# A change to a kernel

A Trainium2 kernel in Tile for eight cores. Each change is traced through the code before it is run; then its result is given, and at the end why.

## The inputs

From the reference program:

~~~python
D_MODEL = 2048
BATCH = 1
SEQ = 256
DEPTH = 2
N_MIXERS = 2
N_MOBA = (DEPTH + 1) // 2
N_RET = DEPTH // 2
MOBA_HEAD_DIM = 128
MOBA_HEADS = D_MODEL // MOBA_HEAD_DIM
MOBA_BLOCK = 256
MOBA_TOPK = 3
MOBA_Q_CHUNK = 32
ROPE_THETA = 10000.0
RET_HEADS = max(4, D_MODEL // 256)
RET_QK_DIM = D_MODEL // RET_HEADS
RET_V_DIM = 2 * D_MODEL // RET_HEADS
RET_CHUNK = 256
GN_EPS = 1e-5
FFN_DIM = 256 * ((8 * D_MODEL // 3 + 255) // 256)
CONV_WIDTH = 3
LN_EPS = 1e-5
DEEPNORM_ALPHA = (2 * DEPTH) ** 0.25
DEEPNORM_BETA = (8 * DEPTH) ** -0.25
PAD_MULT = math.lcm(MOBA_BLOCK, RET_CHUNK, MOBA_Q_CHUNK)
kernel_name = "moba_retnet_convffn_deepnorm_hybrid"
_drawn_inputs = setup_float32
def setup_float32(seed: int = 0) -> dict:
    key = jax.random.key(0)
    ks = jax.random.split(key, 14)
    D, F = D_MODEL, FFN_DIM
    nrm = lambda k, shape, scale: jax.random.normal(k, shape, jnp.float32) * scale
    return {
        "x": nrm(ks[0], (BATCH, SEQ, D), 1.0),
        "moba_wqkv": nrm(ks[1], (N_MOBA, D, 3 * D), D ** -0.5),
        "moba_wo": nrm(ks[2], (N_MOBA, D, D), D ** -0.5 * DEEPNORM_BETA),
        "ret_wq": nrm(ks[3], (N_RET, D, RET_HEADS * RET_QK_DIM), D ** -0.5),
        "ret_wk": nrm(ks[4], (N_RET, D, RET_HEADS * RET_QK_DIM), D ** -0.5),
        "ret_wv": nrm(ks[5], (N_RET, D, RET_HEADS * RET_V_DIM), D ** -0.5),
        "ret_wg": nrm(ks[6], (N_RET, D, RET_HEADS * RET_V_DIM), D ** -0.5),
        "ret_wo": nrm(ks[7], (N_RET, RET_HEADS * RET_V_DIM, D),
                      (RET_HEADS * RET_V_DIM) ** -0.5 * DEEPNORM_BETA),
        "ffn_w_in": nrm(ks[8], (DEPTH, D, 2 * F), D ** -0.5),
        "ffn_conv_w": nrm(ks[9], (DEPTH, CONV_WIDTH, 2 * F), CONV_WIDTH ** -0.5),
        "ffn_conv_b": nrm(ks[10], (DEPTH, 2 * F), 0.01),
        "ffn_w_out": nrm(ks[11], (DEPTH, F, D), F ** -0.5 * DEEPNORM_BETA),
        "ln_g": 1.0 + nrm(ks[12], (DEPTH, 2, D), 0.02),
        "ln_b": nrm(ks[13], (DEPTH, 2, D), 0.02),
    }
def setup_float32(seed=0):
    import zlib
    import numpy as np
    out = dict(_drawn_inputs(seed))
    spreads = {}
    factors = {'ffn_conv_b': 8.0}
    for name, (base, spread) in spreads.items():
        noise = np.random.default_rng([zlib.crc32(name.encode()), seed]).standard_normal(out[name].shape)
        drawn = base * np.exp(spread * noise) if base else spread * noise
        out[name] = __import__('jax').numpy.asarray(drawn.astype(out[name].dtype))
    for name, factor in factors.items():
        out[name] = (out[name] * factor).astype(out[name].dtype)
    return out
def setup_inputs():
    return {k: jnp.asarray(v).astype(jnp.bfloat16) for k, v in setup_float32(0).items()}
~~~

## The kernel

This version passes the check below.

~~~python
import ml_dtypes
import numpy as np
from concourse import mybir
import concourse.bass as bass
BF = mybir.dt.bfloat16
F32 = mybir.dt.float32
ACTF = mybir.ActivationFunctionType
ALU = mybir.AluOpType
AX = mybir.AxisListType
GROUPS = [list(range(8))]
D = 2048
FFN = 5632
FC = FFN // 8
ALPHA = 4.0 ** 0.25
NEG = -1.0e30
def input_shard_spec():
    s = ("core_a", "core_b", "hbm")
    return {
        "moba_wo": (None, s, None),
        "ret_wq": (None, None, s),
        "ret_wk": (None, None, s),
        "ret_wv": (None, None, s),
        "ret_wg": (None, None, s),
        "ret_wo": (None, s, None),
        "ffn_w_out": (None, s, None),
    }
def _tables():
    pos = np.arange(256, dtype=np.float32)
    invm = np.float32(10000.0) ** (-np.arange(0, 128, 2, dtype=np.float32) / np.float32(128))
    am = (pos[:, None] * invm[None, :]).astype(np.float32).T
    cm, sm = np.cos(am), np.sin(am)
    cos_m = np.concatenate([cm, cm], 0)
    sin_m = np.concatenate([-sm, sm], 0)
    invr = np.float32(10000.0) ** (-np.arange(0, 256, 2, dtype=np.float32) / np.float32(256))
    ar = (pos[:, None] * invr[None, :]).astype(np.float32).T
    rope = np.stack([cos_m, sin_m, np.cos(ar), np.sin(ar)], 1).astype(np.float32)
    i = np.arange(128)
    mask = np.where(i[None, :] <= i[:, None], 0.0, NEG).astype(np.float32)
    tok = (((i[:, None] % 32) // 8) == (np.arange(32)[None, :] // 8)).astype(np.float32) / 2048.0
    misc = np.concatenate([mask, tok], 1).astype(np.float32)
    ident = np.eye(128).astype(ml_dtypes.bfloat16)
    lg = np.log1p(-np.exp2(-5.0 - np.arange(8, dtype=np.float32))).astype(np.float32)
    n = np.arange(256, dtype=np.float32)
    m = np.arange(128, dtype=np.float32)
    diff = n[None, :] - m[:, None]
    dec = np.where(diff[None] >= 0, np.exp(np.maximum(diff, 0.0)[None] * lg[:, None, None]), 0.0)
    dec = (dec / 16.0).astype(np.float32).reshape(8 * 128, 256)
    return rope, misc, dec, ident
def kernel(tc, ins, outs):
    nc = tc.nc
    x = ins["x"]
    out = outs[0]
    rope_np, misc_np, dec_np, id_np = _tables()
    rope_d = nc.inline_tensor(rope_np)
    misc_d = nc.inline_tensor(misc_np)
    dec_d = nc.inline_tensor(dec_np)
    id_d = nc.inline_tensor(id_np)
    pid = nc.sync.partition_id()
    sync_dep = mybir.DependencyInfo(mybir.DependencyClass.Sync, mybir.DependencyReason.DATA)
    from contextlib import ExitStack
    es = ExitStack()
    with es:
        cst = es.enter_context(tc.sbuf_pool(name="cst", bufs=1))
        wp = es.enter_context(tc.sbuf_pool(name="wp", bufs=1))
        wk = es.enter_context(tc.sbuf_pool(name="wk", bufs=2))
        ex = es.enter_context(tc.sbuf_pool(name="ex", bufs=2))
        ps1 = es.enter_context(tc.psum_pool(name="ps1", bufs=3))
        ps3 = es.enter_context(tc.psum_pool(name="ps3", bufs=3))
        psm = es.enter_context(tc.psum_pool(name="psm", bufs=2))
        chain = []
        lim = [800 * 1024]
        def load(dst, src, small=False):
            i = nc.sync.dma_start(out=dst, in_=src)
            if small:
                return i
            size = 2
            for n in dst.shape:
                size *= n
            tot = size
            for prev, sz in reversed(chain):
                tot += sz
                if tot > lim[0]:
                    tc.add_manual_dep(i.ins, prev.ins.name, sync_dep, reason="dma throttle")
                    break
            chain.append((i, size))
            return i
        xn = [ex.tile([128, D], BF, name=f"xn{h}", tag="b4", bufs=6) for h in range(2)]
        misc = cst.tile([128, 160], F32, name="misc")
        ident = cst.tile([128, 128], BF, name="ident")
        rope = cst.tile([128, 4, 256], F32, name="rope")
        dec = cst.tile([128, 256], F32, name="dec")
        nc.scalar.dma_start(out=ident[:], in_=id_d[:])
        load(xn[0][:, 0:1024], x[0, 0:128, 0:1024])
        nc.scalar.dma_start(out=misc[:], in_=misc_d[:])
        load(xn[0][:, 1024:2048], x[0, 0:128, 1024:2048])
        def w4(name, tag="w4"):
            return wp.tile([128, 2048], BF, name=name, tag=tag, bufs=12 if tag == "w4" else 6)
        def load_rows(ap, name, rows, cols, dyn=None, tag="w4"):
            per = 2048 // cols
            tiles = []
            for k0 in range(0, rows // 128, per):
                t = w4(f"{name}{k0}", tag)
                tv = t[:].rearrange("p (k c) -> p k c", k=per)
                csl = slice(0, cols) if dyn is None else bass.ds(dyn, cols)
                if per > 1:
                    hp = per // 2 if dyn is not None else per // 4
                    for j in range(per // hp):
                        r0 = (k0 + j * hp) * 128
                        load(tv[:, j * hp:(j + 1) * hp, :], ap[r0:r0 + hp * 128, csl].rearrange("(k p) c -> p k c", p=128))
                else:
                    for j in range(4):
                        load(tv[:, 0, j * 512:(j + 1) * 512], ap[k0 * 128:(k0 + 1) * 128, j * 512:(j + 1) * 512])
                tiles.append(tv)
            def acc(k, c0, c1):
                return tiles[k // per][:, k % per, c0:c1]
            return acc
        wqkv = ins["moba_wqkv"][0]
        aq = load_rows(wqkv, "mq", D, 256, pid * 256)
        nc.scalar.dma_start(out=rope[:, 0:2, 0:128], in_=rope_d[:, 0:2, 0:128])
        load(xn[1][:, 0:1024], x[0, 128:256, 0:1024])
        load(xn[1][:, 1024:2048], x[0, 128:256, 1024:2048])
        ak = load_rows(wqkv, "mk", D, 256, pid * 256 + 2048)
        av = load_rows(wqkv, "mv", D, 256, pid * 256 + 4096)
        load(rope[:, 0:2, 128:256], rope_d[:, 0:2, 128:256], small=True)
        awo = load_rows(ins["moba_wo"][0], "mo", 256, 2048)
        hown = []
        for h in range(2):
            t = wk.tile([128, 256], BF, name=f"xo{h}", tag=f"lnhb{h}")
            load(t[:], x[0, bass.ds(pid * 16 + h * 128, 16), :].rearrange("t (c f) -> (t c) f", c=8), small=True)
            hown.append(t)
        lnt = {}
        def load_ln(i, j):
            for nm in ("g", "b"):
                t = cst.tile([128, 256], BF, name=f"ln{nm}{i}{j}", tag=f"ln{nm}", bufs=4)
                src = ins["ln_" + nm][i, j, :].rearrange("(c f) -> c f", c=8).unsqueeze(0).broadcast_to([16, 8, 256])
                load(t[:], src, small=True)
                lnt[(nm, i, j)] = t
        load_ln(0, 0)
        def load_conv(l):
            st = cst.tile([4, 2, FC], BF, name=f"cst{l}", tag="cstage")
            cw = ins["ffn_conv_w"][l].rearrange("q (g f) -> q g f", g=2)
            cb = ins["ffn_conv_b"][l].rearrange("(g f) -> g f", g=2)
            load(st[0:3, :, :], cw[:, :, bass.ds(pid * FC, FC)], small=True)
            load(st[3:4, :, :], cb[:, bass.ds(pid * FC, FC)].unsqueeze(0), small=True)
            return st
        cstage = [load_conv(0), None]
        SPL = [(0, 384), (384, 704)]
        def load_ffn(l):
            wi = ins["ffn_w_in"][l]
            tiles = {}
            for ci, (c0, c1) in enumerate(SPL):
                w = c1 - c0
                for kk in range(0, 16, 4):
                    for gi in range(2):
                        t = wp.tile([128, 4, w], BF, name=f"wi{l}_{ci}_{kk}_{gi}", tag=f"wi{ci}", bufs=8)
                        for q in range(0, 4, 2):
                            r0 = (kk + q) * 128
                            load(t[:, q:q + 2, :], wi[r0:r0 + 256, bass.ds(pid * FC + gi * FFN + c0, w)].rearrange("(k p) c -> p k c", p=128))
                        tiles[(ci, kk // 4, gi)] = t
            return tiles
        def load_wout(l):
            wo = ins["ffn_w_out"][l]
            ts = []
            for k in range(6):
                n = 128 if k < 5 else 64
                t = wp.tile([128, 2048], BF, name=f"wo{l}_{k}", tag="wo", bufs=6)
                for j in range(4):
                    load(t[0:n, j * 512:(j + 1) * 512], wo[k * 128:k * 128 + n, j * 512:(j + 1) * 512])
                ts.append(t)
            return ts
        wi0 = load_ffn(0)
        lim[0] = 900 * 1024
        wo0 = load_wout(0)
        load_ln(0, 1)
        load(rope[:, 2:4, :], rope_d[:, 2:4, :])
        load(dec[:], dec_d[bass.ds(pid * 128, 128), :], small=True)
        rq = load_rows(ins["ret_wq"][0], "rq", D, 256)
        rk = load_rows(ins["ret_wk"][0], "rk", D, 256)
        rv = load_rows(ins["ret_wv"][0], "rv", D, 512)
        rg = load_rows(ins["ret_wg"][0], "rg", D, 512)
        load_ln(1, 0)
        cstage[1] = load_conv(1)
        load_ln(1, 1)
        rwo = load_rows(ins["ret_wo"][0], "ro", 512, 2048, tag="wo")
        wi1 = load_ffn(1)
        wo1 = load_wout(1)
        mask = misc[:, 0:128]
        tokm = misc[:, 128:160]
        nhalf = cst.tile([128, 1], F32, name="nhalf")
        nc.gpsimd.memset(nhalf[:], -0.5)
        def conv_consts(l):
            p = psm.tile([128, 11, 4], BF, name="cps", tag="m")
            st = cstage[l]
            for gi in range(2):
                for i in range(5):
                    nc.tensor.transpose(p[:, gi * 5 + i, :], st[0:4, gi, i * 128:(i + 1) * 128], ident[0:4, 0:4])
                nc.tensor.transpose(p[gi * 64:gi * 64 + 64, 10, :], st[0:4, gi, 640:704], ident[0:4, 0:4])
            t = cst.tile([128, 11, 4], F32, name=f"cw{l}")
            nc.vector.tensor_copy(t[:], p[:])
            return t
        xT = [ex.tile([128, 16, 128], BF, name=f"xT{h}", tag="b4", bufs=6) for h in range(2)]
        def make_xT(h):
            for g in range(0, 16, 8):
                p = psm.tile([128, 8, 128], BF, name="xtp", tag="m")
                for k in range(8):
                    nc.tensor.transpose(p[:, k, :], xn[h][:, (g + k) * 128:(g + k + 1) * 128], ident[:])
                nc.vector.tensor_copy(xT[h][:, g:g + 4, :], p[:, 0:4, :])
                nc.scalar.copy(xT[h][:, g + 4:g + 8, :], p[:, 4:8, :])
        def reduce_scatter(part):
            m = ex.tile([128, 256], BF, name="rsm")
            with tc.collective(replica_groups=GROUPS, shared_outs=[m[:]], shared_ins=[part[:]], sems=1) as cc:
                (r,) = cc.sems
                n = cc.remote_dma_broadcast_einops(
                    m[:], part[:], remote_sem=r, reduce="R (S t) (c f) -> S (t c) f", op=ALU.add,
                    sizes={"S": 8, "t": 16, "c": 8, "f": 256})
                cc.wait_inc(r, n, acquire=[m[:]], acquire_for_writing=[part[:]])
            return m
        def all_gather(src, dst, pat, sizes=None):
            with tc.collective(replica_groups=GROUPS, shared_outs=[dst], sems=1) as cc:
                (r,) = cc.sems
                n = cc.remote_dma_broadcast_einops(dst, src, remote_sem=r, repeat=pat, sizes=sizes)
                cc.wait_inc(r, n, acquire=[dst])
        def exchange(i, j, h, mode, box):
            m = reduce_scatter(box["part", h])
            yield
            if mode == "out":
                dst = ex.tile([128, 2048], BF, name="fin", tag="b4", bufs=6)
                pat, sizes = "R (t c) f -> S (R t) (c f)", {"R": 8, "t": 16, "c": 8, "f": 256}
            else:
                dst = ex.tile([128, 8, 256], BF, name=f"hT{h}", tag="b4", bufs=6)
                pat, sizes = "R p f -> S p R f", None
            with tc.collective(replica_groups=GROUPS, shared_outs=[dst[:]], sems=1) as cc:
                (r,) = cc.sems
                s = wk.tile([128, 2], F32, name="lns")
                z = wk.tile([128, 2, 32], F32, name="lnz")
                y = wk.tile([128, 256], F32, name="lny")
                nc.vector.scalar_tensor_tensor(y[:], hown[h][:], ALPHA, m[:], op0=ALU.mult, op1=ALU.add, accum_out=s[:, 0:1])
                sq = wk.tile([128, 256], BF, name="lnsq")
                nc.scalar.activation(sq[:], y[:], ACTF.Square, accum_out=s[:, 1:2])
                nc.vector.tensor_scalar(z[:, 0, :], tokm, s[:, 0:1], None, op0=ALU.mult)
                nc.vector.tensor_scalar(z[:, 1, :], tokm, s[:, 1:2], 1e-5 / 32, op0=ALU.mult, op1=ALU.add)
                zt = wk.tile([128, 2, 32], F32, name="lnzt")
                nc.vector.transpose(zt[:].rearrange("p a b -> p (a b)"), z[:].rearrange("p a b -> p (a b)"))
                rr = wk.tile([128, 2], F32, name="lnrr")
                nc.vector.tensor_reduce(rr[:], zt[:], axis=AX.X, op=ALU.add)
                v = wk.tile([128, 1], F32, name="lnv")
                nc.vector.scalar_tensor_tensor(v[:], rr[:, 0:1], rr[:, 0:1], rr[:, 1:2], op0=ALU.mult, op1=ALU.subtract)
                nc.vector.tensor_scalar(v[:], v[:], -1.0, 1e-5, op0=ALU.mult, op1=ALU.max)
                rs = wk.tile([128, 1], F32, name="lnr")
                nc.gpsimd.tensor_tensor(rs[:], v[:], nhalf[:], op=ALU.pow)
                n1 = wk.tile([128, 256], F32, name="lnn")
                nc.vector.scalar_tensor_tensor(n1[:], y[:], rr[:, 0:1], lnt[("g", i, j)][:], op0=ALU.subtract, op1=ALU.mult)
                yield
                hb = wk.tile([128, 256], BF, name="lnhb", tag=f"lnhb{h}")
                nc.vector.scalar_tensor_tensor(hb[:], n1[:], rs[:], lnt[("b", i, j)][:], op0=ALU.mult, op1=ALU.add)
                hown[h] = hb
                if mode == "out":
                    src = hb
                else:
                    yield
                    p = psm.tile([128, 2, 16, 8], BF, name="lntp", tag="m")
                    for s2 in range(2):
                        nc.tensor.transpose(p[:, s2].rearrange("p t c -> p (t c)"), hb[:, s2 * 128:(s2 + 1) * 128], ident[:])
                    src = wk.tile([128, 256], BF, name="lnhs")
                    if mode == "k":
                        ov = src[:].rearrange("p (c s t) -> p s t c", c=8, s=2)
                    else:
                        ov = src[:].rearrange("p (t c s) -> p s t c", c=8, s=2)
                    nc.vector.tensor_copy(ov, p[:])
                n = cc.remote_dma_broadcast_einops(dst[:], src[:], remote_sem=r, repeat=pat, sizes=sizes)
                cc.wait_inc(r, n, acquire=[dst[:]])
            if mode == "out":
                nc.sync.dma_start(out=out[0, h * 128:(h + 1) * 128, :], in_=dst[:])
                return
            box["hT", h] = (hT_k if mode == "k" else hT_t)(dst)
            yield
        def hT_k(dst):
            v = dst[:].rearrange("p r (k t) -> p r k t", k=16)
            return lambda k: v[:, :, k, :]
        def hT_t(dst):
            v = dst[:].rearrange("p r (t k) -> p (r t) k", k=16)
            return lambda k: v[:, :, k]
        def out_proj(h, lhs, rhs, early, late, box):
            part = ex.tile([128, 2048], BF, name="part", tag="b4", bufs=6)
            ks = early + late
            ps = [ps3.tile([128, 512], F32, name="p3") for _ in range(2)]
            def mm(c, p, k):
                nc.tensor.matmul(p[:], lhs(k), rhs(k, c * 512, (c + 1) * 512), start=(k == ks[0]), stop=(k == ks[-1]))
            def evac(c, p):
                if c % 2 == 0:
                    nc.scalar.copy(part[:, c * 512:(c + 1) * 512], p[:])
                else:
                    nc.vector.tensor_copy(part[:, c * 512:(c + 1) * 512], p[:])
            for c in range(2):
                for k in early:
                    mm(c, ps[c], k)
            yield
            for k in late[:-1]:
                for c in range(2):
                    mm(c, ps[c], k)
            for c in range(2):
                mm(c, ps[c], ks[-1])
                evac(c, ps[c])
            for c in range(2, 4):
                p = ps3.tile([128, 512], F32, name="p3")
                for k in ks:
                    mm(c, p, k)
                evac(c, p)
                yield
            box["part", h] = part
        qkT, vt, att = {}, {}, {}
        def moba_qk(h, part, j0=0, j1=32):
            acc = (aq, ak)[part]
            if j0 == 0:
                att["pq", h, part] = ps1.tile([128, 2, 128], F32, name="pqk", tag="s1")
            pq = att["pq", h, part]
            for j in range(j0, j1):
                ti, k = divmod(j, 16)
                nc.tensor.matmul(pq[:, ti, :], acc(k, ti * 128, ti * 128 + 128), xT[h][:, k, :], start=(k == 0), stop=(k == 15))
            if j1 < 32:
                return
            tsl = slice(h * 128, h * 128 + 128)
            cosb = rope[:, 0, tsl].unsqueeze(1).broadcast_to([128, 2, 128])
            sinb = rope[:, 1, tsl].unsqueeze(1).broadcast_to([128, 2, 128])
            sw = wk.tile([128, 2, 128], F32, name="mosw", bufs=2)
            nc.scalar.copy(sw[0:64], pq[64:128])
            nc.scalar.copy(sw[64:128], pq[0:64])
            m1 = wk.tile([128, 2, 128], F32, name="mom1", bufs=2)
            nc.vector.tensor_tensor(m1[:], pq[:], cosb, op=ALU.mult)
            nc.vector.tensor_tensor(sw[:], sw[:], sinb, op=ALU.mult)
            qk = cst.tile([128, 2, 128], BF, name=f"moqk{h}{part}")
            nc.vector.tensor_tensor(qk[:], m1[:], sw[:], op=ALU.add)
            qkT[h, part] = qk
        def moba_v(h, k0, k1):
            if k0 == 0:
                att["pv", h] = ps1.tile([128, 256], F32, name="pv", tag="s1")
            pv = att["pv", h]
            for k in range(k0, k1):
                nc.tensor.matmul(pv[:], xT[h][:, k, :], av(k, 0, 256), start=(k == 0), stop=(k == 15))
            if k1 == 16:
                t = cst.tile([128, 256], BF, name=f"mov{h}")
                nc.scalar.copy(t[:], pv[:])
                vt[h] = t
        def moba_scores(h):
            nk = h + 1
            p = psm.tile([128, 2, 2, 128], F32, name="scps", tag="m")
            for hd in range(2):
                for kb in range(nk):
                    nc.tensor.matmul(p[:, hd, kb, :], qkT[h, 0][:, hd, :], qkT[kb, 1][:, hd, :], start=True, stop=True)
            sc = wk.tile([128, 2, 2, 128], F32, name="sc", bufs=2)
            mb = mask.unsqueeze(1).broadcast_to([128, 2, 128])
            if h == 1:
                nc.scalar.copy(sc[:, :, 0, :], p[:, :, 0, :])
            nc.vector.tensor_tensor(sc[:, :, h, :], p[:, :, h, :], mb, op=ALU.add)
            mx = wk.tile([128, 2], F32, name="mx")
            nc.vector.tensor_reduce(mx[:], sc[:, :, 0:nk, :], axis=AX.XY, op=ALU.max)
            sca = 128.0 ** -0.5
            nc.vector.tensor_scalar(mx[:], mx[:], -sca, None, op0=ALU.mult)
            pe = wk.tile([128, 2, 2, 128], BF, name="pexp", tag="t1k", bufs=6)
            rsum = wk.tile([128, 2], F32, name="rsum")
            for hd in range(2):
                nc.scalar.activation(pe[:, hd, 0:nk, :], sc[:, hd, 0:nk, :], ACTF.Exp, bias=mx[:, hd:hd + 1], scale=sca,
                                     accum_out=rsum[:, hd:hd + 1])
            nc.vector.reciprocal(rsum[:], rsum[:])
            for hd in range(2):
                nc.vector.tensor_scalar(pe[:, hd, 0:nk, :], pe[:, hd, 0:nk, :], rsum[:, hd:hd + 1], None, op0=ALU.mult)
            att["pe", h] = pe
        def moba_pt(h):
            nk = h + 1
            pt = psm.tile([128, 2, 2, 128], BF, name="ptp", tag="m")
            for hd in range(2):
                for kb in range(nk):
                    nc.tensor.transpose(pt[:, hd, kb, :], att["pe", h][:, hd, kb, :], ident[:])
            pts = wk.tile([128, 2, 2, 128], BF, name="pts", tag="t1k", bufs=6)
            nc.vector.tensor_copy(pts[:, :, 0:nk, :], pt[:, :, 0:nk, :])
            att["pts", h] = pts
        def moba_po(h):
            nk = h + 1
            po = psm.tile([128, 2, 128], F32, name="po", tag="m")
            for hd in range(2):
                for kb in range(nk):
                    nc.tensor.matmul(po[:, hd, :], vt[kb][:, hd * 128:(hd + 1) * 128], att["pts", h][:, hd, kb, :],
                                     start=(kb == 0), stop=(kb == nk - 1))
            oT = wk.tile([128, 2, 128], BF, name="oT")
            nc.scalar.copy(oT[:], po[:])
            att["oT", h] = oT
        def moba_out(h, box):
            oT = att["oT", h]
            for _ in out_proj(h, lambda k: oT[:, k, :], lambda k, a, b: awo(k, a, b), [0], [1], box):
                pass
        ubuf = {}
        def ffn(l, h, wi, wo, cw, box):
            hT = box["hT", h]
            if h == 0:
                ub = cst.tile([128, 11, 258], BF, name="ub", tag="ub")
                nc.gpsimd.memset(ub[:, :, 0:2], 0.0)
                ubuf[l] = ub
            ub = ubuf[l]
            t0 = 2 + h * 128
            hid = wk.tile([128, 6, 128], BF, name="hid")
            def lhs(gi, i, k):
                c0 = i * 128
                ci = 0 if c0 < 384 else 1
                c0 -= SPL[ci][0]
                n = min(128, SPL[ci][1] - SPL[ci][0] - c0)
                return wi[(ci, k // 4, gi)][:, k % 4, c0:c0 + n]
            slots = []
            for i in range(5):
                if i == 4:
                    slots.append((10, None))
                slots.append((i, 0))
                slots.append((5 + i, 1))
            c1s, c0s, gts = {}, {}, {}
            def stage1(n):
                ti, gi = slots[n]
                p = ps1.tile([128, 128], F32, name="pu", tag="s1")
                if ti < 10:
                    for k in range(16):
                        nc.tensor.matmul(p[:], lhs(gi, ti % 5, k), hT(k), start=(k == 0), stop=(k == 15))
                else:
                    for g2 in range(2):
                        for k in range(16):
                            nc.tensor.matmul(p[g2 * 64:g2 * 64 + 64, :], lhs(g2, 5, k), hT(k), start=(k == 0), stop=(k == 15))
                nc.scalar.copy(ub[:, ti, t0:t0 + 128], p[:])
                c2 = wk.tile([128, 128], F32, name="c2", bufs=3)
                nc.scalar.activation(c2[:], p[:], ACTF.Identity, bias=cw[:, ti, 3:4], scale=cw[:, ti, 2:3])
                c1 = wk.tile([128, 128], F32, name="c1", bufs=4)
                nc.vector.scalar_tensor_tensor(c1[:], ub[:, ti, t0 - 1:t0 + 127], cw[:, ti, 1:2], c2[:], op0=ALU.mult, op1=ALU.add)
                c1s[n] = c1
            def last(o, ti, c1, a, b):
                nc.vector.scalar_tensor_tensor(o, ub[a:b, ti, t0 - 2:t0 + 126], cw[a:b, ti, 0:1], c1[a:b, :], op0=ALU.mult, op1=ALU.add)
            def stage2(n):
                ti, gi = slots[n]
                if ti < 10:
                    c0 = wk.tile([128, 128], BF, name="c0", bufs=5)
                    last(c0[:], ti, c1s[n], 0, 128)
                    c0s[n] = c0
                else:
                    cg = wk.tile([64, 128], BF, name="cg", bufs=1)
                    cv = wk.tile([64, 128], BF, name="cv", bufs=1)
                    last(cg[:], 10, c1s[n], 0, 64)
                    last(cv[:], 10, c1s[n], 64, 128)
                    c0s[n] = (cg, cv)
            def gelu(n):
                ti, gi = slots[n]
                if ti < 5:
                    gt = wk.tile([128, 128], BF, name="gt", bufs=3)
                    nc.scalar.activation(gt[:], c0s[n][:], ACTF.Gelu_apprx_tanh)
                    gts[ti] = gt
                elif ti == 10:
                    gt = wk.tile([64, 128], BF, name="gt2", bufs=1)
                    nc.scalar.activation(gt[:], c0s[n][0][:], ACTF.Gelu_apprx_tanh)
                    gts[ti] = gt
            def gmul(n):
                ti, gi = slots[n]
                if gi == 1:
                    nc.vector.tensor_tensor(hid[:, ti - 5, :], c0s[n][:], gts[ti - 5][:], op=ALU.mult)
                elif gi is None:
                    nc.vector.tensor_tensor(hid[0:64, 5, :], c0s[n][1][:], gts[10][:], op=ALU.mult)
            for n in range(11):
                stage1(n)
                if n >= 1:
                    stage2(n - 1)
                if n >= 2:
                    gelu(n - 2)
                    if slots[n - 2][1] is not None:
                        gmul(n - 2)
                if n >= 3 and slots[n - 3][1] is None:
                    gmul(n - 3)
                yield
            gmul(8)
            gelu(9)
            stage2(10)
            gmul(10)
            def lo(k):
                return hid[:, k, :] if k < 5 else hid[0:64, 5, :]
            def ro(k, a, b):
                return wo[k][:, a:b] if k < 5 else wo[k][0:64, a:b]
            yield from out_proj(h, lo, ro, [0, 1, 2, 3], [5, 4], box)
        rst = {}
        def retention(h, box):
            hT = box["hT", h]
            pq = ps1.tile([128, 2, 2, 128], F32, name="prq", tag="s1")
            for ti in range(4):
                acc = (rq, rk)[ti // 2]
                o = (ti % 2) * 128
                for k in range(16):
                    nc.tensor.matmul(pq[:, ti // 2, ti % 2, :], acc(k, o, o + 128), hT(k), start=(k == 0), stop=(k == 15))
                yield
            tsl = slice(h * 128, h * 128 + 128)
            m1 = wk.tile([128, 2, 2, 128], F32, name="rom1", bufs=1)
            m2 = wk.tile([128, 2, 2, 128], F32, name="rom2", bufs=1)
            m1f = m1[:].rearrange("p a b t -> p (a b) t")
            m2f = m2[:].rearrange("p a b t -> p (a b) t")
            pqf = pq[:].rearrange("p a b t -> p (a b) t")
            nc.vector.tensor_tensor(m1f, pqf, rope[:, 2, tsl].unsqueeze(1).broadcast_to([128, 4, 128]), op=ALU.mult)
            nc.vector.tensor_tensor(m2f, pqf, rope[:, 3, tsl].unsqueeze(1).broadcast_to([128, 4, 128]), op=ALU.mult)
            qk = cst.tile([128, 2, 2, 128], BF, name=f"rqk{h}")
            nc.vector.tensor_tensor(qk[:, :, 0, :], m1[:, :, 0, :], m2[:, :, 1, :], op=ALU.subtract)
            nc.vector.tensor_tensor(qk[:, :, 1, :], m2[:, :, 0, :], m1[:, :, 1, :], op=ALU.add)
            pv = ps1.tile([128, 512], F32, name="prv", tag="s1")
            for k in range(12):
                nc.tensor.matmul(pv[:], hT(k), rv(k, 0, 512), start=(k == 0), stop=False)
                if k % 4 == 3:
                    yield
            pss = psm.tile([128, 2, 128], F32, name="rss", tag="m")
            rst[h] = [qk, None]
            for mb in range(h + 1):
                for d in range(2):
                    nc.tensor.matmul(pss[:, mb, :], rst[mb][0][:, 1, d, :], qk[:, 0, d, :], start=(d == 0), stop=(d == 1))
            sT = wk.tile([128, 2, 128], BF, name="sT")
            for mb in range(h + 1):
                o = (h - mb) * 128
                nc.vector.tensor_tensor(sT[:, mb, :], pss[:, mb, :], dec[:, o:o + 128], op=ALU.mult)
            for k in range(12, 16):
                nc.tensor.matmul(pv[:], hT(k), rv(k, 0, 512), start=False, stop=(k == 15))
            vt = cst.tile([128, 512], BF, name=f"rvt{h}")
            nc.scalar.copy(vt[:], pv[:])
            rst[h][1] = vt
            yield
            gates = {}
            def gmm(e, k0, k1):
                if k0 == 0:
                    gates["p", e] = ps1.tile([128, 128], F32, name="prg", tag="s1")
                pg = gates["p", e]
                for k in range(k0, k1):
                    nc.tensor.matmul(pg[:], hT(k), rg(k, e * 128, e * 128 + 128), start=(k == 0), stop=(k == 15))
                if k1 == 16:
                    gate = wk.tile([128, 128], BF, name="gate", bufs=4)
                    nc.scalar.activation(gate[:], pg[:], ACTF.Silu)
                    gates[e] = gate
            gmm(0, 0, 16)
            yield
            py = psm.tile([128, 512], F32, name="py", tag="m")
            for mb in range(h + 1):
                nc.tensor.matmul(py[:], sT[:, mb, :], rst[mb][1][:], start=(mb == 0), stop=(mb == h))
            st = wk.tile([128, 6], F32, name="gst")
            nc.vector.bn_stats(st[:], py[:])
            mv = wk.tile([128, 2], F32, name="gmv")
            nc.vector.bn_aggr(mv[:], st[:])
            v = wk.tile([128, 1], F32, name="gv")
            nc.vector.tensor_scalar(v[:], mv[:, 1:2], 1e-5, None, op0=ALU.add)
            rs = wk.tile([128, 1], F32, name="gr")
            nc.gpsimd.tensor_tensor(rs[:], v[:], nhalf[:], op=ALU.pow)
            yn = wk.tile([128, 512], BF, name="yn", tag="t1k", bufs=6)
            nc.vector.tensor_scalar(yn[:], py[:], mv[:, 0:1], rs[:], op0=ALU.subtract, op1=ALU.mult)
            gyT = wk.tile([128, 4, 128], BF, name="gyT", tag="t1k", bufs=6)
            gys = {}
            def gmul(e):
                gy = wk.tile([128, 128], BF, name="gy", bufs=4)
                nc.vector.tensor_tensor(gy[:], yn[:, e * 128:(e + 1) * 128], gates[e][:], op=ALU.mult)
                gys[e] = gy
            def gtr(e):
                pt = psm.tile([128, 128], BF, name="gyp", tag="m")
                nc.tensor.transpose(pt[:], gys[e][:], ident[:])
                nc.scalar.copy(gyT[:, e, :], pt[:])
            gmm(1, 0, 16)
            yield
            gmm(2, 0, 16)
            gmul(0)
            gmul(1)
            yield
            gmm(3, 0, 10)
            gtr(0)
            gtr(1)
            gmul(2)
            gmm(3, 10, 16)
            gmul(3)
            gtr(2)
            op = out_proj(h, lambda k: gyT[:, k, :], lambda k, a, b: rwo(k, a, b), [0, 1], [2, 3], box)
            next(op)
            gtr(3)
            yield
            yield from op
        box = {}
        def steps(g, n):
            for _ in range(n):
                next(g, None)
        def weave(main, side, at):
            at = list(at)
            slot = 0
            for _ in main:
                while at and at[0] <= slot:
                    next(side, None)
                    at.pop(0)
                slot += 1
            for _ in side:
                pass
        E = mybir.EngineType
        with tc.manual_schedule(engines={E.PE, E.Activation, E.DVE, E.Pool}):
            make_xT(0)
            moba_qk(0, 0)
            make_xT(1)
            moba_qk(0, 1)
            moba_qk(1, 0)
            moba_scores(0)
            moba_v(0, 0, 16)
            moba_qk(1, 1, 0, 8)
            moba_pt(0)
            moba_qk(1, 1, 8, 16)
            moba_po(0)
            moba_qk(1, 1, 16, 24)
            moba_out(0, box)
            eA = exchange(0, 0, 0, "k", box)
            next(eA)
            moba_qk(1, 1, 24, 32)
            moba_v(1, 0, 16)
            moba_scores(1)
            cw0 = conv_consts(0)
            moba_pt(1)
            moba_po(1)
            next(eA)
            next(eA)
            moba_out(1, box)
            for _ in eA:
                pass
            eB = exchange(0, 0, 1, "k", box)
            next(eB)
            F = [4, 5, 10]
            R = [5, 6, 8]
            weave(ffn(0, 0, wi0, wo0, cw0, box), eB, [2, 3, 6])
            eA = exchange(0, 1, 0, "t", box)
            next(eA)
            weave(ffn(0, 1, wi0, wo0, cw0, box), eA, F)
            eB = exchange(0, 1, 1, "t", box)
            next(eB)
            cw1 = conv_consts(1)
            weave(retention(0, box), eB, R)
            eA = exchange(1, 0, 0, "k", box)
            next(eA)
            weave(retention(1, box), eA, R)
            eB = exchange(1, 0, 1, "k", box)
            next(eB)
            weave(ffn(1, 0, wi1, wo1, cw1, box), eB, F)
            eA = exchange(1, 1, 0, "out", box)
            next(eA)
            weave(ffn(1, 1, wi1, wo1, cw1, box), eA, F)
            for _ in exchange(1, 1, 1, "out", box):
                pass
~~~

## The check

Each version is built for the chip and then run in the instruction-level simulator with its race detector on. The run must end, and the outputs must be finite and agree with the reference within bounds. A version can fail by a data race, a semaphore race, a deadlock, NaN or inf, wrong values, a read of memory that it has not written, or a refusal by the build. The simulator fills memory that was never written with NaN and refuses most reads of bytes that still belong to an earlier tile. Tile gives a tile its slot at its first write; tiles of one tag take their slots in the order in which the code first writes them, while other ready work may be reordered; a deadlock over slots is found when the kernel is built. The race detector takes semaphore waits and drains, with what follows from them, as order. Queue order serves between TensorE's matmuls and transposes, except in the row-tile case below; on another engine it does not order a compute instruction's write after an earlier compute instruction's read, whatever the distance. It also counts as data races, when nothing orders them, two engines on one PSUM bank and 32-partition quadrant, reads included; two matmuls from different row tiles of one tiling mode into one bank and quadrant; and two Pool instructions in which different Q7 cores both read or both write the same 16 partitions, the cores being counted from each operand's start partition. A wait on an engine's compute instruction covers its earlier compute instructions. Most reads of SBUF or PSUM bytes last written under another tensor's name are refused, padding included.

## Change 1, to the kernel above

~~~diff
--- before.py
+++ after.py
@@ -38,7 +38,8 @@
     mask = np.where(i[None, :] <= i[:, None], 0.0, NEG).astype(np.float32)
     tok = (((i[:, None] % 32) // 8) == (np.arange(32)[None, :] // 8)).astype(np.float32) / 2048.0
     misc = np.concatenate([mask, tok], 1).astype(np.float32)
-    ident = np.eye(128).astype(ml_dtypes.bfloat16)
+    sel = (np.arange(136)[None, :] == (i[:, None] % 16) * 8 + 7).astype(np.float32)
+    ident = np.concatenate([np.eye(128), sel], 1).astype(ml_dtypes.bfloat16)
     lg = np.log1p(-np.exp2(-5.0 - np.arange(8, dtype=np.float32))).astype(np.float32)
     n = np.arange(256, dtype=np.float32)
     m = np.arange(128, dtype=np.float32)
@@ -72,6 +73,8 @@
         def load(dst, src, small=False):
             i = nc.sync.dma_start(out=dst, in_=src)
             if small:
+                if len(chain) >= 3:
+                    tc.add_manual_dep(i.ins, chain[-3][0].ins.name, sync_dep, reason="dma order")
                 return i
             size = 2
             for n in dst.shape:
@@ -84,12 +87,14 @@
                     break
             chain.append((i, size))
             return i
-        xn = [ex.tile([128, D], BF, name=f"xn{h}", tag="b4", bufs=6) for h in range(2)]
+        xn = [wp.tile([128, D], BF, name=f"xn{h}", tag="wo", bufs=6) for h in range(2)]
+        xT = [ex.tile([128, 16, 128], BF, name=f"xT{h}", tag="b4", bufs=5) for h in range(2)]
         misc = cst.tile([128, 160], F32, name="misc")
-        ident = cst.tile([128, 128], BF, name="ident")
+        idsel = cst.tile([128, 264], BF, name="idsel")
+        ident = idsel[:, 0:128]
         rope = cst.tile([128, 4, 256], F32, name="rope")
         dec = cst.tile([128, 256], F32, name="dec")
-        nc.scalar.dma_start(out=ident[:], in_=id_d[:])
+        nc.scalar.dma_start(out=idsel[:], in_=id_d[:])
         load(xn[0][:, 0:1024], x[0, 0:128, 0:1024])
         nc.scalar.dma_start(out=misc[:], in_=misc_d[:])
         load(xn[0][:, 1024:2048], x[0, 0:128, 1024:2048])
@@ -198,12 +203,11 @@
             t = cst.tile([128, 11, 4], F32, name=f"cw{l}")
             nc.vector.tensor_copy(t[:], p[:])
             return t
-        xT = [ex.tile([128, 16, 128], BF, name=f"xT{h}", tag="b4", bufs=6) for h in range(2)]
         def make_xT(h):
             for g in range(0, 16, 8):
                 p = psm.tile([128, 8, 128], BF, name="xtp", tag="m")
                 for k in range(8):
-                    nc.tensor.transpose(p[:, k, :], xn[h][:, (g + k) * 128:(g + k + 1) * 128], ident[:])
+                    nc.tensor.transpose(p[:, k, :], xn[h][:, (g + k) * 128:(g + k + 1) * 128], ident)
                 nc.vector.tensor_copy(xT[h][:, g:g + 4, :], p[:, 0:4, :])
                 nc.scalar.copy(xT[h][:, g + 4:g + 8, :], p[:, 4:8, :])
         def reduce_scatter(part):
@@ -220,17 +224,17 @@
                 (r,) = cc.sems
                 n = cc.remote_dma_broadcast_einops(dst, src, remote_sem=r, repeat=pat, sizes=sizes)
                 cc.wait_inc(r, n, acquire=[dst])
-        def exchange(i, j, h, mode, box):
-            m = reduce_scatter(box["part", h])
-            yield
+        def ln_gather(i, j, h, mode, box, m):
             if mode == "out":
-                dst = ex.tile([128, 2048], BF, name="fin", tag="b4", bufs=6)
-                pat, sizes = "R (t c) f -> S (R t) (c f)", {"R": 8, "t": 16, "c": 8, "f": 256}
+                nd = h + 1
+                pt = 128 // nd
+                dst = [ex.tile([pt, 2048], BF, name="fin", tag="b4", bufs=5) for _ in range(nd)]
+                pat, sizes = "R (t c) f -> S (R t) (c f)", {"R": 8, "t": 16 // nd, "c": 8, "f": 256}
             else:
-                dst = ex.tile([128, 8, 256], BF, name=f"hT{h}", tag="b4", bufs=6)
+                nd = 1
+                dst = [ex.tile([128, 8, 256], BF, name=f"hT{h}", tag="b4", bufs=5)]
                 pat, sizes = "R p f -> S p R f", None
-            with tc.collective(replica_groups=GROUPS, shared_outs=[dst[:]], sems=1) as cc:
-                (r,) = cc.sems
+            with tc.collective(replica_groups=GROUPS, shared_outs=[d[:] for d in dst], sems=nd) as cc:
                 s = wk.tile([128, 2], F32, name="lns")
                 z = wk.tile([128, 2, 32], F32, name="lnz")
                 y = wk.tile([128, 256], F32, name="lny")
@@ -238,11 +242,13 @@
                 sq = wk.tile([128, 256], BF, name="lnsq")
                 nc.scalar.activation(sq[:], y[:], ACTF.Square, accum_out=s[:, 1:2])
                 nc.vector.tensor_scalar(z[:, 0, :], tokm, s[:, 0:1], None, op0=ALU.mult)
+                yield
                 nc.vector.tensor_scalar(z[:, 1, :], tokm, s[:, 1:2], 1e-5 / 32, op0=ALU.mult, op1=ALU.add)
                 zt = wk.tile([128, 2, 32], F32, name="lnzt")
                 nc.vector.transpose(zt[:].rearrange("p a b -> p (a b)"), z[:].rearrange("p a b -> p (a b)"))
                 rr = wk.tile([128, 2], F32, name="lnrr")
                 nc.vector.tensor_reduce(rr[:], zt[:], axis=AX.X, op=ALU.add)
+                yield
                 v = wk.tile([128, 1], F32, name="lnv")
                 nc.vector.scalar_tensor_tensor(v[:], rr[:, 0:1], rr[:, 0:1], rr[:, 1:2], op0=ALU.mult, op1=ALU.subtract)
                 nc.vector.tensor_scalar(v[:], v[:], -1.0, 1e-5, op0=ALU.mult, op1=ALU.max)
@@ -260,20 +266,49 @@
                     yield
                     p = psm.tile([128, 2, 16, 8], BF, name="lntp", tag="m")
                     for s2 in range(2):
-                        nc.tensor.transpose(p[:, s2].rearrange("p t c -> p (t c)"), hb[:, s2 * 128:(s2 + 1) * 128], ident[:])
+                        nc.tensor.transpose(p[:, s2].rearrange("p t c -> p (t c)"), hb[:, s2 * 128:(s2 + 1) * 128], ident)
                     src = wk.tile([128, 256], BF, name="lnhs")
                     if mode == "k":
                         ov = src[:].rearrange("p (c s t) -> p s t c", c=8, s=2)
                     else:
                         ov = src[:].rearrange("p (t c s) -> p s t c", c=8, s=2)
                     nc.vector.tensor_copy(ov, p[:])
-                n = cc.remote_dma_broadcast_einops(dst[:], src[:], remote_sem=r, repeat=pat, sizes=sizes)
-                cc.wait_inc(r, n, acquire=[dst[:]])
+                np_ = 128 // nd
+                ns = [cc.remote_dma_broadcast_einops(d[:], src[q * np_:(q + 1) * np_, :], remote_sem=r, repeat=pat, sizes=sizes)
+                      for q, (d, r) in enumerate(zip(dst, cc.sems))]
+                for d, r, n in zip(dst, cc.sems, ns):
+                    cc.wait_inc(r, n, acquire=[d[:]])
             if mode == "out":
-                nc.sync.dma_start(out=out[0, h * 128:(h + 1) * 128, :], in_=dst[:])
+                ov = out[0, h * 128:(h + 1) * 128, :].rearrange("(R q t) f -> q R t f", R=8, q=nd)
+                for q, d in enumerate(dst):
+                    nc.sync.dma_start(out=ov[q], in_=d[:])
                 return
-            box["hT", h] = (hT_k if mode == "k" else hT_t)(dst)
-            yield
+            box["hT", h] = (hT_k if mode == "k" else hT_t)(dst[0])
+            yield
+        def exchange(i, j, h, mode, box):
+            m = reduce_scatter(box["part", h])
+            yield
+            yield from ln_gather(i, j, h, mode, box, m)
+        def exchange_fast(i, j, h, mode, box):
+            rv = [ex.tile([128, 1024], BF, name="rv", tag="rv", bufs=2) for _ in range(2)]
+            with tc.collective(replica_groups=GROUPS, shared_outs=[t[:] for t in rv], sems=2) as cc:
+                yield
+                part = box["part", h]
+                ns = []
+                for q in range(2):
+                    ns.append(cc.remote_dma_broadcast_einops(
+                        rv[q][:], part[:, q * 1024:(q + 1) * 1024], remote_sem=cc.sems[q],
+                        rearrange="R (S t) f -> S (R t) f", sizes={"R": 8, "S": 8, "t": 16}))
+                    if q == 0:
+                        yield
+                for q in range(2):
+                    cc.wait_inc(cc.sems[q], ns[q], acquire=[rv[q][:]])
+            yield
+            ps = psm.tile([128, 256], F32, name="rsum", tag="m")
+            for c in range(8):
+                nc.tensor.matmul(ps[:], idsel[:, 135 - c:263 - c], rv[c // 4][:, (c % 4) * 256:(c % 4) * 256 + 256],
+                                 start=(c == 0), stop=(c == 7))
+            yield from ln_gather(i, j, h, mode, box, ps)
         def hT_k(dst):
             v = dst[:].rearrange("p r (k t) -> p r k t", k=16)
             return lambda k: v[:, :, k, :]
@@ -281,7 +316,8 @@
             v = dst[:].rearrange("p r (t k) -> p (r t) k", k=16)
             return lambda k: v[:, :, k]
         def out_proj(h, lhs, rhs, early, late, box):
-            part = ex.tile([128, 2048], BF, name="part", tag="b4", bufs=6)
+            part = ex.tile([128, 2048], BF, name="part", tag="b4", bufs=5)
+            box["part", h] = part
             ks = early + late
             ps = [ps3.tile([128, 512], F32, name="p3") for _ in range(2)]
             def mm(c, p, k):
@@ -301,13 +337,17 @@
             for c in range(2):
                 mm(c, ps[c], ks[-1])
                 evac(c, ps[c])
+            yield
             for c in range(2, 4):
                 p = ps3.tile([128, 512], F32, name="p3")
                 for k in ks:
                     mm(c, p, k)
-                evac(c, p)
+                if c == 2:
+                    evac(c, p)
+                else:
+                    nc.scalar.copy(part[:, 1536:1792], p[:, 0:256])
+                    nc.vector.tensor_copy(part[:, 1792:2048], p[:, 256:512])
                 yield
-            box["part", h] = part
         qkT, vt, att = {}, {}, {}
         def moba_qk(h, part, j0=0, j1=32):
             acc = (aq, ak)[part]
@@ -347,7 +387,7 @@
             for hd in range(2):
                 for kb in range(nk):
                     nc.tensor.matmul(p[:, hd, kb, :], qkT[h, 0][:, hd, :], qkT[kb, 1][:, hd, :], start=True, stop=True)
-            sc = wk.tile([128, 2, 2, 128], F32, name="sc", bufs=2)
+            sc = wk.tile([128, 2, 2, 128], F32, name="sc", tag="t2k", bufs=2)
             mb = mask.unsqueeze(1).broadcast_to([128, 2, 128])
             if h == 1:
                 nc.scalar.copy(sc[:, :, 0, :], p[:, :, 0, :])
@@ -370,7 +410,7 @@
             pt = psm.tile([128, 2, 2, 128], BF, name="ptp", tag="m")
             for hd in range(2):
                 for kb in range(nk):
-                    nc.tensor.transpose(pt[:, hd, kb, :], att["pe", h][:, hd, kb, :], ident[:])
+                    nc.tensor.transpose(pt[:, hd, kb, :], att["pe", h][:, hd, kb, :], ident)
             pts = wk.tile([128, 2, 2, 128], BF, name="pts", tag="t1k", bufs=6)
             nc.vector.tensor_copy(pts[:, :, 0:nk, :], pt[:, :, 0:nk, :])
             att["pts", h] = pts
@@ -386,9 +426,8 @@
             att["oT", h] = oT
         def moba_out(h, box):
             oT = att["oT", h]
-            for _ in out_proj(h, lambda k: oT[:, k, :], lambda k, a, b: awo(k, a, b), [0], [1], box):
-                pass
-        ubuf = {}
+            return out_proj(h, lambda k: oT[:, k, :], lambda k, a, b: awo(k, a, b), [0], [1], box)
+        ubuf, mixw = {}, {}
         def ffn(l, h, wi, wo, cw, box):
             hT = box["hT", h]
             if h == 0:
@@ -411,6 +450,12 @@
                 slots.append((i, 0))
                 slots.append((5 + i, 1))
             c1s, c0s, gts = {}, {}, {}
+            if h == 0:
+                mixw[l] = wp.tile([128, 16, 128], BF, name=f"mx{l}", tag="mx", bufs=1)
+            mx = mixw[l]
+            def mix(kk):
+                for gi in range(2):
+                    nc.gpsimd.tensor_copy(mx[:, kk * 4:kk * 4 + 4, gi * 64:gi * 64 + 64], wi[(1, kk, gi)][:, :, 256:320])
             def stage1(n):
                 ti, gi = slots[n]
                 p = ps1.tile([128, 128], F32, name="pu", tag="s1")
@@ -418,9 +463,8 @@
                     for k in range(16):
                         nc.tensor.matmul(p[:], lhs(gi, ti % 5, k), hT(k), start=(k == 0), stop=(k == 15))
                 else:
-                    for g2 in range(2):
-                        for k in range(16):
-                            nc.tensor.matmul(p[g2 * 64:g2 * 64 + 64, :], lhs(g2, 5, k), hT(k), start=(k == 0), stop=(k == 15))
+                    for k in range(16):
+                        nc.tensor.matmul(p[:], mx[:, k, :], hT(k), start=(k == 0), stop=(k == 15))
                 nc.scalar.copy(ub[:, ti, t0:t0 + 128], p[:])
                 c2 = wk.tile([128, 128], F32, name="c2", bufs=3)
                 nc.scalar.activation(c2[:], p[:], ACTF.Identity, bias=cw[:, ti, 3:4], scale=cw[:, ti, 2:3])
@@ -467,6 +511,8 @@
                         gmul(n - 2)
                 if n >= 3 and slots[n - 3][1] is None:
                     gmul(n - 3)
+                if h == 0 and 2 <= n < 6:
+                    mix(n - 2)
                 yield
             gmul(8)
             gelu(9)
@@ -488,8 +534,8 @@
                     nc.tensor.matmul(pq[:, ti // 2, ti % 2, :], acc(k, o, o + 128), hT(k), start=(k == 0), stop=(k == 15))
                 yield
             tsl = slice(h * 128, h * 128 + 128)
-            m1 = wk.tile([128, 2, 2, 128], F32, name="rom1", bufs=1)
-            m2 = wk.tile([128, 2, 2, 128], F32, name="rom2", bufs=1)
+            m1 = wk.tile([128, 2, 2, 128], F32, name="rom1", tag="t2k", bufs=2)
+            m2 = wk.tile([128, 2, 2, 128], F32, name="rom2", tag="t2k", bufs=2)
             m1f = m1[:].rearrange("p a b t -> p (a b) t")
             m2f = m2[:].rearrange("p a b t -> p (a b) t")
             pqf = pq[:].rearrange("p a b t -> p (a b) t")
@@ -552,7 +598,7 @@
                 gys[e] = gy
             def gtr(e):
                 pt = psm.tile([128, 128], BF, name="gyp", tag="m")
-                nc.tensor.transpose(pt[:], gys[e][:], ident[:])
+                nc.tensor.transpose(pt[:], gys[e][:], ident)
                 nc.scalar.copy(gyT[:, e, :], pt[:])
             gmm(1, 0, 16)
             yield
@@ -595,45 +641,51 @@
             moba_qk(1, 0)
             moba_scores(0)
             moba_v(0, 0, 16)
-            moba_qk(1, 1, 0, 8)
+            moba_qk(1, 1, 0, 24)
             moba_pt(0)
-            moba_qk(1, 1, 8, 16)
+            xA = exchange_fast(0, 0, 0, "k", box)
+            next(xA)
+            moba_qk(1, 1, 24, 28)
             moba_po(0)
-            moba_qk(1, 1, 16, 24)
-            moba_out(0, box)
-            eA = exchange(0, 0, 0, "k", box)
-            next(eA)
-            moba_qk(1, 1, 24, 32)
+            moba_qk(1, 1, 28, 32)
+            op = moba_out(0, box)
+            steps(op, 2)
+            next(xA)
+            steps(op, 3)
+            next(xA)
             moba_v(1, 0, 16)
             moba_scores(1)
             cw0 = conv_consts(0)
+            steps(xA, 3)
             moba_pt(1)
+            next(xA)
             moba_po(1)
-            next(eA)
-            next(eA)
-            moba_out(1, box)
-            for _ in eA:
-                pass
+            op = moba_out(1, box)
+            next(op)
+            next(xA)
+            steps(op, 9)
+            next(xA, None)
             eB = exchange(0, 0, 1, "k", box)
             next(eB)
-            F = [4, 5, 10]
-            R = [5, 6, 8]
-            weave(ffn(0, 0, wi0, wo0, cw0, box), eB, [2, 3, 6])
+            F = [5, 6, 7, 8, 11]
+            weave(ffn(0, 0, wi0, wo0, cw0, box), eB, [4, 5, 6, 7, 10])
             eA = exchange(0, 1, 0, "t", box)
             next(eA)
             weave(ffn(0, 1, wi0, wo0, cw0, box), eA, F)
             eB = exchange(0, 1, 1, "t", box)
             next(eB)
             cw1 = conv_consts(1)
-            weave(retention(0, box), eB, R)
+            weave(retention(0, box), eB, F)
             eA = exchange(1, 0, 0, "k", box)
             next(eA)
-            weave(retention(1, box), eA, R)
+            weave(retention(1, box), eA, F)
             eB = exchange(1, 0, 1, "k", box)
             next(eB)
             weave(ffn(1, 0, wi1, wo1, cw1, box), eB, F)
             eA = exchange(1, 1, 0, "out", box)
             next(eA)
-            weave(ffn(1, 1, wi1, wo1, cw1, box), eA, F)
-            for _ in exchange(1, 1, 1, "out", box):
-                pass
+            xB = exchange_fast(1, 1, 1, "out", box)
+            def both():
+                yield from eA
+                yield from xB
+            weave(ffn(1, 1, wi1, wo1, cw1, box), both(), [5, 6, 7, 8, 12, 14])
~~~

### Trace

1. The hunks, in order.
- `_tables`: `ident` becomes [128, 264], the identity plus a selector `sel` of 136 columns.
- `load`: a small load gets a sync dependency on `chain[-3]`.
- `xn` moves to pool `wp`, tag "wo" (6 slots); `xT` is declared earlier; tag "b4" goes from 6 to 5; `idsel` replaces `ident`.
- `exchange` is split: `ln_gather` (two more yields, one or two destinations with `sems=nd`) and the new `exchange_fast` (tag "rv", two semaphores, PE reduction into a PSUM tile of tag "m").
- `out_proj`: publishes `part` at its start, has one more yield, and splits chunk 3 between ScalarE and VectorE.
- `sc`, `rom1`, `rom2` share tag "t2k", 2 slots.
- `ffn`: a GpSimd copy builds `mx`; the 64+64 tail matmuls become one of 128 columns.
- The schedule at the bottom is re-woven.

2. Selector. `sel[i, j]` is 1 where j = (i%16)*8+7. The stationary operand `idsel[:, 135 - c:263 - c]` has column m at j = 7-c+m, so it is 1 where m = (i%16)*8+c. For c=0 the columns are 135..262, for c=3 132..259, for c=7 128..255; all lie inside 264. Row i of `rv` is R*16+t, so the product lands on partition t*8+c, summed over the eight R. That is the "(t c) f" layout of `hown`. The moving slice `(c % 4) * 256` of `rv[c // 4]` is chunk c. The accumulation has one start and one stop, and 256 fp32 fit in one bank. Values are right.

3. Are `rv` and `part` written before use? "R (S t) f -> S (R t) f" with 8, 8, 16 fills 128 rows of 1024 columns, whole tile. Moba: `steps(op, 2)` passes the early yield and the new one, so chunks 0 and 1 (columns 0:1024) have been evacuated in program order; then `next(xA)` sends q=0. `steps(op, 3)` finishes chunks 2 and 3; `next(xA)` sends q=1 and waits on both semaphores, each with its own count. End: `ffn` yields at slots 0..10, `out_proj` at 11, 12, 13, 14. The list [5, 6, 7, 8, 12, 14] gives eA `z0`, `rr`, `n1`, then at slot 8 eA's gather and output, after which `both()` runs on into xB's first yield. Slot 12 sends columns 0:1024 (evacuated), slot 14 the rest. `box["part", 1]` is read after the yield, when the generator at slot 11 has set it anew. No stale `part` is sent.

4. Is `part` safe to reuse without `shared_ins`? The send here has no `reduce`, as the gather's send of `lnhs` has none; the source is a local tile named as an operand, so Tile tracks that read. The writes to columns 1024:2048 during the q=0 send are disjoint from it.

5. Yields of `ln_gather` in mode "k": after `z0`, `rr`, `n1`, `hb`, and the end: five. `[4, 5, 6, 7, 10]` and `F` give five. `steps(xA, 3)` reaches `n1`, the next one `hb`, the one after `next(op)` the gather and `box["hT", 0]`, before `ffn(0, 0)` starts. Retention has yields up to slot 14, so slot 11 exists. Collectives are never open two at once.

6. Two-part output. For h=1, `nd`=2: `hb` rows 0:64 are t 0..7, rows 64:128 t 8..15; destination row R*8+t of a [64, 2048] tile. The output view "(R q t) f" with R=8, q=2 gives t=8, so row R*16+q*8+t. Correct. The shape [8, 8, 2048] against [64, 2048] differs in rank, as `load_ln`'s [16, 8, 256] against [128, 256] does in a DMA the build accepts, with equal element counts in the same order.

7. Slots, tag "b4" (5). First writes: `xT0`, `xT1`, `part0`, `hT0`, `part1`, then `hT1`, which takes a slot of `xT0`, finished by then. In `ffn(0, 0)`: `part1`, `hT0`, `hT1`, new `part`: four. At the end: `hT1`, fin, `part1`, fin, fin: five, with `hT0` and the old `part` finished earlier. No cycle. Tag "wo": `xn0`, `xn1`, then six `wo0`; `wo0_4` waits for `make_xT`, which needs only `ident` and `xn`, both loaded earlier. Tag "t2k": the two `sc` end before `rom1`, `rom2`. The small-load dependency points at an earlier DMA, and the work that frees the slots for which such DMAs wait needs none of the small loads hung on them, so it adds no cycle.

8. PSUM tag "m" (2): `rsum` is released after the `y` instruction; in PE order each later tile follows. Chunk 3 is read by ScalarE and VectorE from one bank; Tile serialises same-bank pairs of two engines within a tensor, and `y` reads one PSUM operand only (`hown` is in SBUF).

9. `mx`: the `ci`=1 tile starts at column 384, so `256:320` is 640..703. `mix(0..3)` run at n=2..5, covering k 0..15 and both halves; the slot list puts `(10, None)` at index 8, so `stage1(8)` reads after all eight copies. All are bf16 SBUF to SBUF on GpSimd from partition 0, one core per 16 partitions. For l=1 the one slot is released by `ffn(0, 1)`, earlier in the order. Rows 0:64 remain gate, 64:128 value.

10. Space in bytes per partition, 32-byte rounded. `cst`: 26496 with `idsel` at 544. `wp`: 49152 + 24576 + 24576 + 20480 + 4096 = 122880. `wk`: about 37760 with "t2k" 4096. `ex`: 20480 + 1024 + 4096 = 25600. Total 212736. The Trainium skill puts about 208 KiB, 212992, as usable after the descriptor scratch. It fits by a thin margin; the change adds 288 to the former total.

11. Weighing. No unordered access, cycle or wrong index was found. The riskiest new access is the send of half of `part` while the other half is still being written; the yield placed after the evacuation of chunks 0 and 1 closes it. The space margin is thin but positive. The forecast is a pass.

Verdict before the run: it passes the check (chance of passing: 80 in 100).

### Result

The version passed the check.

## Why change 1 passed

A near version deadlocked:

~~~text
concourse.bass_interp.DeadlockException: Deadlock detected!
Tile wo0_5_249 (needed by I-250, InstDMACopy from kernel.py::74) is waiting for a slot of tag 'wo' of pool 'wp' (bufs=6); all of that tag's slots are held by wo0_0_224, wo0_1_229, wo0_2_234, wo0_3_239, wo0_4_244, xn1_122.
If the tiles on a line above must be live at the same time, raise bufs= for their tag or give some of them another tag.
Core 0, ins I-255, InstDMACopy from kernel.py::74 deadlocked waiting for instruction I-251, InstDMACopy from kernel.py::74 to complete in instruction I-255
[cut]
~~~

From that version to this one:

~~~diff
--- before.py
+++ after.py
@@ -89,5 +89,5 @@
             return i
         xn = [wp.tile([128, D], BF, name=f"xn{h}", tag="wo", bufs=6) for h in range(2)]
-        xT = [wp.tile([128, 16, 128], BF, name=f"xT{h}", tag="wo", bufs=6) for h in range(2)]
+        xT = [ex.tile([128, 16, 128], BF, name=f"xT{h}", tag="b4", bufs=5) for h in range(2)]
         misc = cst.tile([128, 160], F32, name="misc")
         idsel = cst.tile([128, 264], BF, name="idsel")
~~~

The weak place is `xn` taking tag "wo", whose 6 slots `wo0` also needs. `xn0` and `xn1` are written first, `wo0_0` to `wo0_3` fill the other four, and `wo0_4` and `wo0_5` need the slots of `xn0` and `xn1`. Those come free only when `make_xT` has transposed both tiles.

The line that keeps this right is `xT = [ex.tile(... tag="b4", bufs=5) ...]`. There `xT0` and `xT1` are first in their tag and find empty slots, so the "m" tiles of `make_xT(0)` can be emptied, `make_xT(1)` runs and `xn1` is freed.

The near version differed only in that line, with `xT` under "wo". Rule, from the settled terms of the check: slots of a tag are given in the order of first writes. `xT0` is first written after every `load_wout` line, so it stood behind `wo0_5`.

The two "m" slots let both transpose groups of `xn0` finish, which freed its slot for `wo0_4`. `make_xT(1)` could not begin, so `xn1` stayed. The message lists exactly that: `wo0_0` to `wo0_4` and `xn1_122` hold the slots, and `wo0_5_249` waits. The "m" link is likely; the message names only "wo". The near version gave no program.

On a chip. No chip run of this version is shown, and a pass in the simulator leaves that open.

The trace in hindsight. The forecast was right. Step 7 decided it: it counted `xn0`, `xn1` and six `wo0` on "wo", and put `xT0`, `xT1` first on "b4".

Step 7 is false in "which needs only `ident` and `xn`": `make_xT` also needs two "m" tiles per half and a slot for `xT`, and that slot is what the near version lacked. It also follows only `wo0_4`; `wo0_5`, which needs `xn1`, is the tile that stuck.

Recounted, the columns, slots, yields and bytes of steps 2, 3, 5, 9 and 10 hold, with a total of 212736, a thin margin below the about 208 KiB. Step 4 rested on a guess that Tile tracks the pushed source. The pass settles the slot doubt and the space doubt for this build.

To carry over. When a tile moves to a tag that later preloads share, follow what must be written before it is released, and check that no such tile waits for a slot of the same tag behind those preloads.
